# A change to a kernel

A Trainium2 kernel in raw Bass. Each change is traced through the code before it is run; then its result is given, and at the end why.

## The inputs

From the reference program:

~~~python
D_MODEL = 1024
BATCH = 1
SEQ = 512
DEPTH = 1
MEM_LEN = 256
EPS = 1e-6
POOL_WINDOWS = (2, 4, 8, 16)
POOL_GROUPS = len(POOL_WINDOWS)
POOL_GROUP_DIM = D_MODEL // 8
POOL_WIDTH = POOL_GROUPS * POOL_GROUP_DIM
MAX_WINDOW = max(POOL_WINDOWS)
SWA_HEAD_DIM = 64
SWA_HEADS = D_MODEL // SWA_HEAD_DIM
SWA_KV_HEADS = 2
SWA_GROUP = SWA_HEADS // SWA_KV_HEADS
SWA_WIDTH = SWA_HEADS * SWA_HEAD_DIM
SWA_KV_WIDTH = SWA_KV_HEADS * SWA_HEAD_DIM
WINDOW = 128
BLOCK = 128
ROPE_THETA = 10000.0
MEM_HEADS = 4
MEM_HEAD_DIM = D_MODEL // 8
MEM_WIDTH = MEM_HEADS * MEM_HEAD_DIM
N_BRANCHES = 3
IN_WIDTH = POOL_WIDTH + SWA_WIDTH + 2 * SWA_KV_WIDTH + MEM_WIDTH + N_BRANCHES * D_MODEL
PEER_HEADS = 8
N_KEYS = 128
N_EXPERTS = N_KEYS * N_KEYS
PEER_KEY_DIM = 256
PEER_HALF = PEER_KEY_DIM // 2
PEER_TOPK = 16
PEER_CHUNK = 128
NEG_INF = -1e30
kernel_name = "hybrid_pool_swa_mem_peer_block"
_drawn_inputs = setup_inputs
def setup_inputs(seed: int = 0) -> dict:
    key = jax.random.key(seed)
    ks = jax.random.split(key, 24)
    L, D = DEPTH, D_MODEL
    nrm = jax.random.normal
    x = nrm(ks[0], (BATCH, SEQ, D), jnp.float32)
    mem = nrm(ks[1], (BATCH, MEM_LEN, D), jnp.float32)
    positions = (jnp.arange(SEQ, dtype=jnp.int32)[None, :]
                 + jax.random.randint(ks[2], (BATCH, 1), 0, 1024, dtype=jnp.int32))
    return {
        "x": x,
        "mem": mem,
        "positions": positions,
        "norm1_g": 1.0 + 0.05 * nrm(ks[3], (L, D), jnp.float32),
        "mem_norm_g": 1.0 + 0.05 * nrm(ks[4], (L, D), jnp.float32),
        "w_in": nrm(ks[5], (L, D, IN_WIDTH), jnp.float32) * D ** -0.5,
        "w_pool": nrm(ks[6], (L, POOL_GROUPS, POOL_GROUP_DIM, POOL_GROUP_DIM), jnp.float32) * POOL_GROUP_DIM ** -0.5,
        "pool_scale": 1.0 + 0.1 * nrm(ks[7], (L, POOL_WIDTH), jnp.float32),
        "attn_sinks": 0.5 * nrm(ks[8], (L, SWA_HEADS), jnp.float32),
        "w_mem_kv": nrm(ks[9], (L, D, 2 * MEM_WIDTH), jnp.float32) * D ** -0.5,
        "w_branch_pool": nrm(ks[10], (L, POOL_WIDTH, D), jnp.float32) * POOL_WIDTH ** -0.5,
        "w_branch_swa": nrm(ks[11], (L, SWA_WIDTH, D), jnp.float32) * SWA_WIDTH ** -0.5,
        "w_branch_mem": nrm(ks[12], (L, MEM_WIDTH, D), jnp.float32) * MEM_WIDTH ** -0.5,
        "w_out": nrm(ks[13], (L, D, D), jnp.float32) * D ** -0.5,
        "norm2_g": 1.0 + 0.05 * nrm(ks[14], (L, D), jnp.float32),
        "peer_w_q": nrm(ks[15], (L, D, PEER_HEADS * PEER_KEY_DIM), jnp.float32) * D ** -0.5,
        "peer_sub_keys": nrm(ks[16], (L, PEER_HEADS, 2, N_KEYS, PEER_HALF), jnp.float32) * PEER_HALF ** -0.5,
        "peer_u": nrm(ks[17], (L, N_EXPERTS, D), jnp.float32) * D ** -0.5,
        "peer_v": nrm(ks[18], (L, N_EXPERTS, D), jnp.float32) * 0.5,
        "final_norm_g": 1.0 + 0.05 * nrm(ks[19], (D,), jnp.float32),
    }
def setup_inputs(seed=0):
    import zlib
    import numpy as np
    out = dict(_drawn_inputs(seed))
    spreads = {}
    factors = {'mem_norm_g': 3.722, 'attn_sinks': 8.0}
    for name, (base, spread) in spreads.items():
        noise = np.random.default_rng([zlib.crc32(name.encode()), seed]).standard_normal(out[name].shape)
        drawn = base * np.exp(spread * noise) if base else spread * noise
        out[name] = __import__('jax').numpy.asarray(drawn.astype(out[name].dtype))
    for name, factor in factors.items():
        out[name] = (out[name] * factor).astype(out[name].dtype)
    return out
~~~

## The kernel

This version passes the check below. Parts that the changes do not touch are left out, as marked.

~~~python
import math
from contextlib import ExitStack
import concourse.bass as bass
import numpy as np
from concourse import mybir
T, D, P = 512, 1024, 128
TT, KC = T // P, D // P
M = 256
MT = M // P
HEAD, WINDOW = 64, 128
POOL_WINDOWS = (2, 4, 8, 16)
PAD = max(POOL_WINDOWS)
PEER_H, TOPK, NKEYS = 8, 16, 128
HK = PEER_H * TOPK
NEXP = NKEYS * NKEYS
NI = NEXP // P
NEG = -1e30
BELOW = -3.0e38
EPS = 1e-6
S_KM, S_VM, S_K, S_V, S_POOL = 0, 4, 8, 9, 10
S_Q, S_QM, S_GATE = 14, 22, 26
GATE_CHUNKS = 5
S_OUT = S_GATE + GATE_CHUNKS * KC
S_PQ = S_OUT + KC
S_U = S_PQ + 2 * PEER_H
S_EV = S_U + NI
CHUNKS = S_EV + NI
RAW = 4
Q_ORDER = [q // 2 + 4 * (q % 2) for q in range(8)]
R_KM, R_K, R_V, R_POOL, R_Q, R_QM, R_PQ, R_U = 0, 4, 5, 6, 10, 18, 22, 38
I_PLAIN, I_GATES = 48, 64
I_SPREAD = 2
I_TAIL = NI - I_PLAIN - I_GATES
TOK_I = T // I_GATES
STAGE_T = 64
BLOCKS = T // STAGE_T
PER = STAGE_T // TOK_I
GROUP = 8
SMALLS = 6
QUARTERED = 28
AHEAD = 6
GATE_PARTS, GATE_SCALE = 2, 2.0 ** 15
def build(nc, dram, out):
    f32, f32r, f16, u32, i32 = (mybir.dt.float32, mybir.dt.float32r, mybir.dt.float16,
                                mybir.dt.uint32, mybir.dt.int32)
    ACT, ALU, AX = mybir.ActivationFunctionType, mybir.AluOpType, mybir.AxisListType
    with ExitStack() as ctx:
        arena_size = 212800
        arena = ctx.enter_context(nc.sbuf_tensor("arena", [P, arena_size], mybir.dt.uint8))
# ... lines 50 to 52 left out
            def __init__(self, at):
                self.at = at
# ... lines 55 to 63 left out
        x_sb = keep("x_sb", [TT, D])
        hT_hi = keep("hT_hi", [KC, T], f32r)
        hT_lo = keep("hT_lo", [KC, T], f32r)
        raw = keep("raw", [RAW, D])
        w_hi = keep("w_hi", [2, D], f32r)
        w_lo = keep("w_lo", [2, D], f32r)
        subkeys = keep("subkeys", [2 * PEER_H, NKEYS])
        ident = keep("ident", [P])
# ... lines 72 to 127 left out
        assert TT * 2 * 2 * WINDOW * 4 <= p.at - max(a.at, g.at)
        prob = (prob0, prob1)
        r = Place(front)
        abuf = r("abuf", [2, T])
        IF = r("IF", [TT, HK])
        JF = r("JF", [TT, HK])
        FV = r("FV", [TT, HK])
        GT = r("GT", [T])
        R1 = r("R1", [T])
        gsm = r("gsm", [TT * PEER_H])
        I2 = r("I2", [T, 2], f16)
        J2 = r("J2", [T, 2], f16)
        G2 = r("G2", [GATE_PARTS, T, 2], f16)
        eqI = r("eqI", [2, TOK_I, NKEYS], f16)
        ohJ = r("ohJ", [2, TOK_I, NKEYS], f16)
        ohI = r("ohI", [2, GATE_PARTS, TOK_I, NKEYS], f16)
        late = r.at
        sc = r("sc", [TT, 2 * PEER_H, NKEYS])
        cand = r("cand", [PEER_H, TOPK * TOPK])
        cand2 = r("cand2", [PEER_H, TOPK * TOPK])
        top = r("top", [PEER_H, 2, TOPK])
        topi = r("topi", [PEER_H, 2, TOPK], u32)
        topf = r("topf", [PEER_H, 2, TOPK])
        fin = r("fin", [PEER_H, TOPK])
        fpos = r("fpos", [HK], u32)
        fsel = r("fsel", [HK], u32)
        fself = r("fself", [HK])
        scur = cand
        scur2 = cand2
        qs = r("qs", [2, T])
        x2n = Place(late)("x2n", [TT, D])
        gstage = Place(late)("gstage", [2, NKEYS, STAGE_T])
        v = Place(late)
        a_in = v("a_in", [4, T])
        g_in = v("g_in", [2, BLOCKS, GROUP, STAGE_T])
        wf = v("wf", [2, T])
        wT_hi = v("wT_hi", [2, T], f32r)
        wT_lo = v("wT_lo", [2, T], f32r)
        gfin = v("gfin", [D])
        junk = v("junk", [D])
        bank = [ctx.enter_context(nc.psum_tensor(f"bank{b}", [P, 512], f32)) for b in range(8)]
        def mem_scores(u, n):
            return bank[2 + 2 * (u % 2) + n // 2][:, n % 2 * M:(n % 2 + 1) * M]
        def sem(name):
            return ctx.enter_context(nc.semaphore(name))
        raw_loaded = [sem(f"raw_loaded{i}") for i in range(RAW)]
        hi_ready, lo_ready, chunk_used = sem("hi_ready"), sem("lo_ready"), sem("chunk_used")
        proj_read = sem("proj_read")
# ... lines 176 to 199 left out
        spread, spread_read = sem("spread"), sem("spread_read")
        hot_ready, gate_mm, gate_read = sem("hot_ready"), sem("gate_mm"), sem("gate_read")
        a_stored = [sem("a_stored0"), sem("a_stored1")]
        g_stored = [sem("g_stored0"), sem("g_stored1")]
        a_loaded = [sem(f"a_loaded{i}") for i in range(4)]
        g_loaded = [sem(f"g_loaded{i}") for i in range(2)]
        summed = sem("summed")
        gfin_loaded = sem("gfin_loaded")
        weighted, weighted_hi, weighted_lo = sem("weighted"), sem("weighted_hi"), sem("weighted_lo")
        x3_ready, final_std, final_ready, out_stored = (sem("x3_ready"), sem("final_std"),
# ... lines 210 to 212 left out
            def __init__(self, eng, own):
                self.eng, self.own, self.value, self.made = eng, own, 0, 0
# ... lines 215 to 219 left out
        def _(sp):
# ... lines 221 to 223 left out
            def load(n, slot, fresh=False):
                if not fresh:
                    sp.wait_ge(lo_ready, n - RAW + 1)
                sp.dma_start(raw[:, slot, :], stream[bass.ds(n, 1), :, :].rearrange("n p c -> p (n c)")
                             ).then_inc(raw_loaded[slot], 16)
# ... lines 229 to 245 left out
                    load(n0 + k, k)
            for n in range(first_u // RAW * RAW, first_u):
                load(n, n % RAW)
            def store_a(i, parity):
                sp.wait_ge(proj_read, i + (R_U + 1))
                sp.dma_start(a_rows[bass.ds(i, 1), :, :].rearrange("n p c -> p (n c)"),
                             abuf[:, parity, :]).then_inc(a_stored[parity], 16)
            def store_g(block, half, piece):
                q = NI // GROUP // 4
# ... lines 255 to 336 left out
        def _(pool):
# ... lines 338 to 355 left out
            def low(n, k, pieces=1):
                pool.wait_ge(hi_ready, n + 1)
                for at in range(0, D, D // pieces):
                    cols = slice(at, at + D // pieces)
                    last = pool.tensor_tensor(w_lo[:, k % 2, cols], raw[:, k % RAW, cols],
                                              w_hi[:, k % 2, cols].bitcast(f32), ALU.subtract)
                last.then_inc(lo_ready, 1)
            with pool.Fori(0, QUARTERED - RAW + 1, RAW) as n0:
                for k in range(RAW):
                    low(n0 + k, k, pieces=4)
            with pool.Fori(QUARTERED, CHUNKS // RAW * RAW - RAW + 1, RAW) as n0:
                for k in range(RAW):
                    low(n0 + k, k)
            for n in range(CHUNKS // RAW * RAW, CHUNKS):
                low(n, n)
        @block.tensor
        def _(pe):
            passes = ((w_hi, 0), (w_hi, 1), (w_lo, 0))
            def chunk(n):
                pe.wait_ge(lo_ready, n + 1)
            def product(dst, slot, rhs, k0=0, k1=KC, r0=0, used=True, before=None):
                for k in range(k0, k1):
                    if before is not None:
                        before(k)
                    for wi, (w, low) in enumerate(passes):
                        last = pe.matmul(dst, w[:, slot, k * P:(k + 1) * P], rhs[low][:, r0 + k - k0, :],
                                         start=(k == k0 and wi == 0), stop=(k == k1 - 1 and wi == 2))
                if used:
                    last.then_inc(chunk_used, 1)
                return last
            hT = (hT_hi, hT_lo)
            memT = (memT_hi, memT_lo)
            yT = (yT_hi, yT_lo)
            def project(n, rn, rhs, cols=T, strict=False, before=None):
                chunk(n)
                if strict:
# ... lines 392 to 404 left out
            def split_ready(base):
                return lambda k: pe.wait_ge(turned_lo, base + k + 1)
# ... lines 407 to 547 left out
            def spread_sum(slot, lhs, first, final, before=None, order=range(TT)):
                for t in order:
                    if before is not None:
                        before(t)
                    for w, low_l in ((w_hi, 0), (w_lo, 0), (w_hi, 1)):
                        for half in range(2):
                            last = pe.matmul(bank[2 * t + half][:, :], lhs[low_l][:, t * P:(t + 1) * P],
                                             w[:, slot, half * 512:(half + 1) * 512],
                                             start=first and low_l == 0 and w is w_hi, stop=final and low_l == 1)
                    if final and t < TT - 1:
                        last.then_inc(summed, 1)
                last.then_inc(chunk_used, 1)
# ... lines 560 to 581 left out
            def sub_scores(c0, dc):
                b = dc % 2
                pe.wait_ge(proj_read, c0 + (R_PQ + dc + 1))
                pe.wait_ge(sub_read, c0 + (dc + 1))
                for t in range(TT):
                    last = pe.matmul(bank[2 + b][:, t * P:(t + 1) * P], qs[:, b, t * P:(t + 1) * P],
                                     subkeys[:, bass.ds(c0 + dc, 1), :], start=True, stop=True)
                last.then_inc(sub_done, 1)
# ... lines 590 to 596 left out
                sub_scores(2 * PEER_H - 2, dc)
            def experts(i0, di):
                n, rn = S_U + di, R_U + di
                chunk(n + i0)
                pe.wait_ge(proj_read, rn - 1 + i0)
                product(bank[rn % 2][:, :], n % 2, hT)
            with pe.Fori(0, I_PLAIN - I_SPREAD - 2 + 1, 2) as i0:
                for di in range(2):
                    experts(i0, di)
            pe.wait_ge(sub_read, 2 * PEER_H + 2)
            pe.wait_ge(retrieved, 1)
            for j, src in enumerate((IF, JF, FV)):
                for t in range(TT):
                    last = pe.transpose(bank[2 + j][:, t * P:(t + 1) * P], src[:, t, :], ident[:, :])
                last.then_inc(spread, 1)
            for di in range(I_SPREAD):
                experts(I_PLAIN - I_SPREAD, di)
            pe.wait_ge(spread_read, 1)
            with pe.Fori(0, I_GATES - 2 + 1, 2) as i0:
                for di in range(2):
# ... lines 617 to 627 left out
            with pe.Fori(I_PLAIN + I_GATES, NI - 1, 2) as i0:
                for di in range(2):
                    experts(i0, di)
            pe.wait_ge(gate_read, 2 * I_GATES + 2)
            def a_read(t):
                if t == 0:
                    pe.wait_ge(proj_read, R_U + NI)
            def weigh(i0, di, first=False, final=False):
                n = S_EV + di
                chunk(n + i0)
                pe.wait_ge(weighted_lo, i0 + (di + 1))
                spread_sum(n % 2, (wT_hi[:, di % 2, :], wT_lo[:, di % 2, :]), first, final,
                           before=a_read if first else None, order=(1, 2, 3, 0) if first else range(TT))
            for i in range(2):
                weigh(0, i, first=(i == 0))
            with pe.Fori(2, NI - 2 - 2 + 1, 2) as i0:
# ... lines 644 to 648 left out
        def _(act):
# ... lines 650 to 652 left out
            def split(base, loop=0):
                slot = base % RAW
                act.wait_ge(raw_loaded[slot], loop * (16 // RAW) + (base // RAW + 1) * 16)
                if base >= 2:
                    act.wait_ge(chunk_used, loop + (base - 1))
                act.activation(w_hi[:, base % 2, :], raw[:, slot, :], ACT.Copy).then_inc(hi_ready, 1)
# ... lines 659 to 681 left out
            def x_deviation(t):
                act.wait_ge(x_loaded[t], 16)
                deviation(xn, x_sb, t, 2 + t)
# ... lines 685 to 762 left out
            def outputs_high(row, made):
                act.wait_ge(attended, made)
                act.activation(yT_hi[:, row, :], bank[1][:, :], ACT.Copy).then_inc(y_hi, 1)
# ... lines 766 to 823 left out
            def gelu(i0, di):
                base = S_U + di
                split(base + 2, loop=i0)
                act.wait_ge(chunk_used, base + 1 + i0)
                if not (isinstance(i0, int) and i0 + di < 2):
                    act.wait_ge(a_stored[di % 2], (i0 + (di - di % 2)) * 8)
                act.activation(abuf[:, di % 2, :], bank[(R_U + di) % 2][:, :],
                               ACT.Gelu_apprx_tanh).then_inc(proj_read, 1)
            for i in range(4):
                gelu(0, i)
# ... lines 834 to 836 left out
            act.wait_ge(shifted, 1)
            act.activation(FV[:, :, :], FV[:, :, :], ACT.Exp).then_inc(exp_final, 1)
            for di in range(4):
                gelu(I_PLAIN - 4, di)
            act.sem_inc(gate_read, 2)
            def gates_out(i0, first=False):
                for half in range(2):
                    if not first:
                        act.wait_ge(g_stored[half], i0 * (4 * 16 // (2 * PER)))
                    for k in range(PER):
                        di = half * PER + k
                        gelu(i0 + I_PLAIN, di)
                        for b in range(2):
                            act.wait_ge(gate_mm, i0 * 2 + (2 * di + b + 1))
                            t0 = k * TOK_I + b * TOK_I // 2
                            act.activation(gstage[:, half, :, t0:t0 + TOK_I // 2].rearrange("p i t -> p t i"),
                                           bank[2 + b][:, :].rearrange("p (t i) -> p t i", i=NKEYS),
                                           ACT.Copy, scale=1.0 / GATE_SCALE).then_inc(gate_read, 1)
            gates_out(0, first=True)
            with act.Fori(2 * PER, I_GATES - 2 * PER + 1, 2 * PER) as i0:
                gates_out(i0)
            def weigh_high(i0, di):
                act.wait_ge(weighted, i0 + (di + 1))
                act.activation(wT_hi[:, di % 2, :], wf[:, di % 2, :], ACT.Copy).then_inc(weighted_hi, 1)
            with act.Fori(I_PLAIN + I_GATES, NI - 7, 4) as i0:
                for di in range(4):
                    gelu(i0, di)
            for di in range(4):
                if di == 3:
                    weigh_high(0, 0)
                gelu(NI - 4, di)
            with act.Fori(0, NI - 4 - 4 + 1, 4) as i0:
                for di in range(4):
                    weigh_high(i0, di + 1)
                    split(S_EV + di + 2, loop=i0)
            for i in range(NI - 4, NI - 1):
                weigh_high(0, i + 1)
                if i < NI - 2:
                    split(S_EV + i + 2)
# ... lines 876 to 881 left out
        def _(dve):
# ... lines 883 to 887 left out
            def normalise(dst, src, t, col):
                dve.tensor_scalar(dst[:, t, :], src[:, t, :], rstd[:, col:col + 1], None, ALU.mult).then_inc(normed, 1)
# ... lines 890 to 1082 left out
            def best(src, spare, vals, inds):
                for s_, v_ in zip(src, vals):
                    dve.max(v_[:, 0:8], s_)
                dve.drain()
                for s_, z_, v_, i_ in zip(src, spare, vals, inds):
                    dve.max_index(i_[:, 0:8], v_[:, 0:8], s_)
                    dve.match_replace(z_, v_[:, 0:8], s_, BELOW)
                dve.drain()
                for z_, v_ in zip(spare, vals):
                    dve.max(v_[:, 8:16], z_)
                dve.drain()
                for z_, v_, i_ in zip(spare, vals, inds):
                    dve.max_index(i_[:, 8:16], v_[:, 8:16], z_)
                dve.drain()
            with dve.Fori(0, TT) as t:
                scur4 = scur[:, :, :].rearrange("p h (q n) -> p (h q) n", q=2)
                dve.tensor_copy(scur4.unsqueeze(1), sc[:, bass.ds(t, 1), :, :])
                dve.drain()
                best([s1(scur, h, q) for h, q in halves], [s1(scur2, h, q) for h, q in halves],
                     [top[:, h, q, :] for h, q in halves], [topi[:, h, q, :] for h, q in halves])
                dve.tensor_copy(topf[:, :, :, :], topi[:, :, :, :])
                grid = [P, PEER_H, TOPK, TOPK]
                dve.tensor_tensor(cand[:, :, :].rearrange(all2, a=TOPK),
                                  top[:, :, 0, :].unsqueeze(3).broadcast_to(grid),
                                  top[:, :, 1, :].unsqueeze(2).broadcast_to(grid), ALU.add)
                dve.drain()
                best([hrow(cand, h) for h in range(PEER_H)], [hrow(cand2, h) for h in range(PEER_H)],
                     [hrow(fin, h) for h in range(PEER_H)],
                     [fpos[:, h * TOPK:(h + 1) * TOPK] for h in range(PEER_H)])
                dve.tensor_tensor(FV[:, bass.ds(t, 1), :].rearrange("p a (h k) -> p (a h) k", h=PEER_H), fin[:, :, :],
                                  fin[:, :, 0:1].broadcast_to([P, PEER_H, TOPK]), ALU.subtract)
                for q, dst in ((0, IF), (1, JF)):
                    if q == 0:
# ... lines 1116 to 1119 left out
                        dve.drain()
                    dve.tensor_copy(fself[:, :], fsel[:, :])
                    dve.drain()
                    flat = [P, HK, TOPK]
                    pick = cand[:, :, :].rearrange("p h (k a) -> p (h k) a", a=TOPK)
                    dve.tensor_tensor(pick, fself[:, :].unsqueeze(2).broadcast_to(flat),
                                      iota_k[:, :].unsqueeze(1).broadcast_to(flat), ALU.is_equal)
                    dve.drain()
                    pick4 = cand[:, :, :].rearrange(all2, a=TOPK)
                    dve.tensor_tensor(pick4, pick4, topf[:, :, q, :].unsqueeze(2).broadcast_to(grid), ALU.mult)
                    dve.drain()
                    dve.tensor_reduce(dst[:, bass.ds(t, 1), :].rearrange("p a n -> p (a n)"), pick,
                                      AX.X, ALU.add)
                    dve.drain()
            dve.drain().then_inc(shifted, 1)
            dve.wait_ge(exp_final, 1)
            rows3 = FV[:, :, :].rearrange("p t (h k) -> p (t h) k", k=TOPK)
            step(dve.reduce_sum(gsm[:, :], rows3, AX.X))
            step(dve.reciprocal(gsm[:, :], gsm[:, :]))
            dve.tensor_tensor(rows3, rows3, gsm[:, :].unsqueeze(2).broadcast_to([P, TT * PEER_H, TOPK]),
                              ALU.mult).then_inc(retrieved, 1)
            dve.wait_ge(spread, 3)
            def pairs(src):
                return src.unsqueeze(2).broadcast_to([P, T, 2])
            dve.tensor_copy(I2[:, :, :], pairs(bank[2][:, :]))
            dve.tensor_copy(J2[:, :, :], pairs(bank[3][:, :]))
            dve.tensor_scalar(G2[:, 0, :, :], pairs(bank[4][:, :]), GATE_SCALE, None, ALU.mult)
            dve.tensor_scalar(GT[:, :], bank[4][:, :], GATE_SCALE, None, ALU.mult).then_inc(spread_read, 1)
            dve.wait_ge(spread_read, 1)
            step(dve.tensor_tensor(R1[:, :], GT[:, :], G2[:, 0, :, 0], ALU.subtract))
            step(dve.tensor_copy(G2[:, 1, :, :], pairs(R1[:, :])))
# ... lines 1151 to 1153 left out
            def one_hots(i0, di, first=False):
                toks = bass.ds(i0 * TOK_I + di * TOK_I, TOK_I)
                def over_keys(src):
                    return src.unsqueeze(2).broadcast_to(keys)
                dve.tensor_tensor(eqI[:, di, :, :].rearrange(wide, e=2), ramp, over_keys(I2[:, toks, :]), ALU.is_equal)
                if not first:
                    dve.wait_ge(gate_mm, i0 * 2 + (2 * di - 2))
                dve.tensor_tensor(ohJ[:, di, :, :].rearrange(wide, e=2), ramp, over_keys(J2[:, toks, :]), ALU.is_equal)
                dve.drain()
                for q in range(GATE_PARTS):
                    last = dve.tensor_tensor(ohI[:, di, q, :, :].rearrange(wide, e=2),
                                             eqI[:, di, :, :].rearrange(wide, e=2),
                                             over_keys(G2[:, q, toks, :]), ALU.mult)
                last.then_inc(hot_ready, 1)
            for di in range(2):
                one_hots(0, di, first=True)
            with dve.Fori(2, I_GATES - 2 + 1, 2) as i0:
                for di in range(2):
                    one_hots(i0, di)
            def weigh(i0, di, first=False):
                dve.wait_ge(a_loaded[di % 4], i0 * 4 + (di // 4 + 1) * 16)
                if di % GROUP == 0:
                    dve.wait_ge(g_loaded[di // GROUP], i0 + 16)
                if not first:
                    dve.wait_ge(chunk_used, i0 + (S_EV + di - 1))
                tiles = "p (b t) -> p b t"
                dve.tensor_tensor(wf[:, di % 2, :].rearrange(tiles, b=BLOCKS),
                                  a_in[:, di % 4, :].rearrange(tiles, b=BLOCKS),
                                  g_in[:, di // GROUP, :, di % GROUP, :], ALU.mult).then_inc(weighted, 1)
                dve.wait_ge(weighted_hi, i0 + (di + 1))
                dve.tensor_tensor(wT_lo[:, di % 2, :], wf[:, di % 2, :], wT_hi[:, di % 2, :].bitcast(f32),
                                  ALU.subtract).then_inc(weighted_lo, 1)
            for i in range(16):
                weigh(0, i, first=(i < 2))
            with dve.Fori(16, NI - 15, 16) as i0:
                for di in range(16):
                    weigh(i0, di)
            dve.wait_ge(gfin_loaded, 16)
            for t in range(TT):
                if t < TT - 1:
                    dve.wait_ge(summed, TT - 1 + t + 1)
                else:
                    dve.wait_ge(chunk_used, CHUNKS)
                for half in range(2):
                    cols = slice(half * 512, (half + 1) * 512)
# ... lines 1199 to 1205 left out
def layout(inputs):
# ... lines 1207 to 1210 left out
    k0 = q0 + swa_w
# ... lines 1212 to 1214 left out
    def cols(w, idx):
        w = w[:, idx]
        return w.reshape(-1, P, P).transpose(1, 0, 2).reshape(P, -1)
    chunks = [cols(w_kv, slice(h * P, (h + 1) * P)) for h in range(4)]
# ... lines 1219 to 1232 left out
    chunks += list(f("w_out")[0].reshape(KC, P, D))
    chunks += [cols(f("peer_w_q")[0], slice(c * P, (c + 1) * P)) for c in range(2 * PEER_H)]
    u = f("peer_u")[0].reshape(NI, P, KC, P).transpose(0, 3, 2, 1).reshape(NI, P, D)
    stream = np.concatenate([np.stack(chunks), u, f("peer_v")[0].reshape(NI, P, D)], axis=0)
    assert stream.shape == (CHUNKS, P, D)
    half = HEAD // 2
    inv = (10000.0 ** (-np.arange(half, dtype=np.float64) / half)).astype(np.float32)
    sign = np.where(np.arange(P) % HEAD < half, -1.0, 1.0).astype(np.float32)
# ... lines 1241 to 1248 left out
        "freq": freq,
        "subkeys": f("peer_sub_keys")[0].reshape(2 * PEER_H, NKEYS, P).transpose(2, 0, 1),
        "gfin": f("final_norm_g").reshape(1, D),
    }
def kernel(**inputs):
    import concourse.bacc as _bacc
    from concourse.bass_utils import run_bass_kernel_spmd as _run
    nc = _bacc.Bacc("TRN2", target_bir_lowering=False, num_devices=1)
    arrays, dram = {}, {}
    for name, a in layout(inputs).items():
        arrays[name] = np.ascontiguousarray(a)
        dram[name] = nc.dram_tensor(name, arrays[name].shape, mybir.dt.from_np(arrays[name].dtype),
                                    kind="ExternalInput").ap()
    for name, shape in (("a", (NI, P, T)),
                        ("g", (NI // GROUP, P, BLOCKS, GROUP * STAGE_T))):
        dram[name] = nc.dram_tensor(name + "_rows", shape, mybir.dt.float32, kind="Internal").ap()
    out = nc.dram_tensor("out", (T, D), mybir.dt.float32, kind="ExternalOutput").ap()
    build(nc, dram, out)
    r = _run(nc, [arrays], core_ids=[0])
    return r.results[0]["out"].reshape(1, T, D)
~~~

## The check

Each version is built for the chip and then run in the instruction-level simulator with its race detector on. The run must end, and the outputs must be finite and agree with the reference within bounds. A version can fail by a data race, a semaphore race, a deadlock, NaN or inf, wrong values, a read of memory that it has not written, or a refusal by the build. The simulator fills memory that was never written with NaN and refuses most reads of bytes that still belong to an earlier tile.

## Change 1, to the kernel above

~~~diff
--- before.py
+++ after.py
@@ -7,6 +7,8 @@
 TT, KC = T // P, D // P
 M = 256
 MT = M // P
+TD = T - P
+DENSE = slice(P, T)
 HEAD, WINDOW = 64, 128
 POOL_WINDOWS = (2, 4, 8, 16)
 PAD = max(POOL_WINDOWS)
@@ -28,17 +30,33 @@
 RAW = 4
 Q_ORDER = [q // 2 + 4 * (q % 2) for q in range(8)]
 R_KM, R_K, R_V, R_POOL, R_Q, R_QM, R_PQ, R_U = 0, 4, 5, 6, 10, 18, 22, 38
-I_PLAIN, I_GATES = 48, 64
+I_PLAIN, I_GATES = 64, 48
 I_SPREAD = 2
 I_TAIL = NI - I_PLAIN - I_GATES
-TOK_I = T // I_GATES
-STAGE_T = 64
-BLOCKS = T // STAGE_T
+TOK_I = TD // I_GATES
+STAGE_T = 48
+BLOCKS = TD // STAGE_T
 PER = STAGE_T // TOK_I
 GROUP = 8
 SMALLS = 6
 QUARTERED = 28
 AHEAD = 6
+SLOTS = 8
+TOP_DOTS, TAIL_DOTS = 12, 12
+GATE_DOTS0 = (TT - 1) * TOP_DOTS
+LATE_DOTS0 = GATE_DOTS0 + I_GATES + TAIL_DOTS
+GELU_I = 28
+GATHER_C = 14
+def late_dots(i):
+    if i < GELU_I - 2:
+        return min(HK, LATE_DOTS0 + (i + 1) * 4 // 3)
+    return min(2 * HK, HK + max(0, i - GELU_I + 1) * 4 // 3)
+def gather_after(g):
+    if g < GATE_DOTS0:
+        return GATHER_C + 2 + g * 13 // 10
+    if g < LATE_DOTS0:
+        return I_PLAIN + g - GATE_DOTS0 - SLOTS + 2
+    return NI - 4 + next(i for i in range(NI) if late_dots(i) > g)
 GATE_PARTS, GATE_SCALE = 2, 2.0 ** 15
 def build(nc, dram, out):
     f32, f32r, f16, u32, i32 = (mybir.dt.float32, mybir.dt.float32r, mybir.dt.float16,
@@ -128,20 +146,18 @@
         assert TT * 2 * 2 * WINDOW * 4 <= p.at - max(a.at, g.at)
         prob = (prob0, prob1)
         r = Place(front)
-        abuf = r("abuf", [2, T])
+        abuf = r("abuf", [2, TD])
         IF = r("IF", [TT, HK])
         JF = r("JF", [TT, HK])
         FV = r("FV", [TT, HK])
-        GT = r("GT", [T])
-        R1 = r("R1", [T])
-        gsm = r("gsm", [TT * PEER_H])
-        I2 = r("I2", [T, 2], f16)
-        J2 = r("J2", [T, 2], f16)
-        G2 = r("G2", [GATE_PARTS, T, 2], f16)
-        eqI = r("eqI", [2, TOK_I, NKEYS], f16)
-        ohJ = r("ohJ", [2, TOK_I, NKEYS], f16)
-        ohI = r("ohI", [2, GATE_PARTS, TOK_I, NKEYS], f16)
+        asel = r("asel", [HK])
+        wsel = r("wsel", [HK])
+        idx = r("idx", [2, HK], u32)
+        x2n = Place(r.at)("x2n", [TT, D])
+        gain2 = Place(r.at + 4 * TT * D)("gain2", [D])
+        rows = r("rows", [SLOTS, D])
         late = r.at
+        assert late <= y.at
         sc = r("sc", [TT, 2 * PEER_H, NKEYS])
         cand = r("cand", [PEER_H, TOPK * TOPK])
         cand2 = r("cand2", [PEER_H, TOPK * TOPK])
@@ -152,20 +168,30 @@
         fpos = r("fpos", [HK], u32)
         fsel = r("fsel", [HK], u32)
         fself = r("fself", [HK])
-        scur = cand
         scur2 = cand2
         qs = r("qs", [2, T])
-        x2n = Place(late)("x2n", [TT, D])
-        gstage = Place(late)("gstage", [2, NKEYS, STAGE_T])
+        o = Place(late)
+        GT = o("GT", [TD])
+        R1 = o("R1", [TD])
+        gsm = o("gsm", [TT * PEER_H])
+        I2 = o("I2", [TD, 2], f16)
+        J2 = o("J2", [TD, 2], f16)
+        G2 = o("G2", [GATE_PARTS, TD, 2], f16)
+        eqI = o("eqI", [2, TOK_I, NKEYS], f16)
+        ohJ = o("ohJ", [2, TOK_I, NKEYS], f16)
+        ohI = o("ohI", [2, GATE_PARTS, TOK_I, NKEYS], f16)
+        gstage = o("gstage", [2, NKEYS, STAGE_T])
         v = Place(late)
-        a_in = v("a_in", [4, T])
+        a_in = v("a_in", [4, TD])
         g_in = v("g_in", [2, BLOCKS, GROUP, STAGE_T])
-        wf = v("wf", [2, T])
-        wT_hi = v("wT_hi", [2, T], f32r)
-        wT_lo = v("wT_lo", [2, T], f32r)
+        wf = v("wf", [2, TD])
+        wT_hi = v("wT_hi", [2, TD], f32r)
+        wT_lo = v("wT_lo", [2, TD], f32r)
         gfin = v("gfin", [D])
         junk = v("junk", [D])
-        bank = [ctx.enter_context(nc.psum_tensor(f"bank{b}", [P, 512], f32)) for b in range(8)]
+        both01 = ctx.enter_context(nc.psum_tensor("both01", [P, 1024], f32))
+        bank = [both01[:, 0:512], both01[:, 512:1024]]
+        bank += [ctx.enter_context(nc.psum_tensor(f"bank{b}", [P, 512], f32)) for b in range(2, 8)]
         def mem_scores(u, n):
             return bank[2 + 2 * (u % 2) + n // 2][:, n % 2 * M:(n % 2 + 1) * M]
         def sem(name):
@@ -203,6 +229,9 @@
         g_stored = [sem("g_stored0"), sem("g_stored1")]
         a_loaded = [sem(f"a_loaded{i}") for i in range(4)]
         g_loaded = [sem(f"g_loaded{i}") for i in range(2)]
+        gain2_loaded, ids_ready, dotted, selected = (sem("gain2_loaded"), sem("ids_ready"), sem("dotted"),
+                                                     sem("selected"))
+        gathered = [sem(f"gathered{i}") for i in range(SLOTS)]
         summed = sem("summed")
         gfin_loaded = sem("gfin_loaded")
         weighted, weighted_hi, weighted_lo = sem("weighted"), sem("weighted_hi"), sem("weighted_lo")
@@ -246,6 +275,8 @@
                     load(n0 + k, k)
             for n in range(first_u // RAW * RAW, first_u):
                 load(n, n % RAW)
+            sp.wait_ge(chunk_used, S_OUT)
+            sp.dma_start(gain2[:, :], dram["gain2"].broadcast_to([P, D])).then_inc(gain2_loaded, 16)
             def store_a(i, parity):
                 sp.wait_ge(proj_read, i + (R_U + 1))
                 sp.dma_start(a_rows[bass.ds(i, 1), :, :].rearrange("n p c -> p (n c)"),
@@ -363,11 +394,26 @@
             with pool.Fori(0, QUARTERED - RAW + 1, RAW) as n0:
                 for k in range(RAW):
                     low(n0 + k, k, pieces=4)
-            with pool.Fori(QUARTERED, CHUNKS // RAW * RAW - RAW + 1, RAW) as n0:
+            with pool.Fori(QUARTERED, S_U // RAW * RAW - RAW + 1, RAW) as n0:
                 for k in range(RAW):
                     low(n0 + k, k)
-            for n in range(CHUNKS // RAW * RAW, CHUNKS):
+            for n in range(S_U // RAW * RAW, S_U):
                 low(n, n)
+            table = dram["stream"].rearrange("n p c -> (n p) c")
+            def gather(g):
+                if g == 0:
+                    pool.wait_ge(ids_ready, 1)
+                if g >= SLOTS:
+                    pool.wait_ge(dotted, g - SLOTS + 1)
+                pool.indirect_dma_start(rows[:, g % SLOTS, :], None, table,
+                                        bass.IndirectOffsetOnAxis(idx[:, g // HK, g % HK:g % HK + 1], 0)
+                                        ).then_inc(gathered[g % SLOTS], 16)
+            g = 0
+            for c in range(2 * NI):
+                low(S_U + c, S_U + c)
+                while g < 2 * HK and gather_after(g) <= c:
+                    gather(g)
+                    g += 1
         @block.tensor
         def _(pe):
             passes = ((w_hi, 0), (w_hi, 1), (w_lo, 0))
@@ -383,6 +429,17 @@
                 if used:
                     last.then_inc(chunk_used, 1)
                 return last
+            def dense_product(dst, n, slot):
+                pe.wait_ge(hi_ready, n + 1)
+                for k in range(KC):
+                    for low in range(2):
+                        pe.matmul(dst, w_hi[:, slot, k * P:(k + 1) * P], hT[low][:, k, DENSE],
+                                  start=(k == 0 and low == 0), stop=False)
+                pe.wait_ge(lo_ready, n + 1)
+                for k in range(KC):
+                    last = pe.matmul(dst, w_lo[:, slot, k * P:(k + 1) * P], hT_hi[:, k, DENSE],
+                                     start=False, stop=(k == KC - 1))
+                last.then_inc(chunk_used, 1)
             hT = (hT_hi, hT_lo)
             memT = (memT_hi, memT_lo)
             yT = (yT_hi, yT_lo)
@@ -597,17 +654,16 @@
                 sub_scores(2 * PEER_H - 2, dc)
             def experts(i0, di):
                 n, rn = S_U + di, R_U + di
-                chunk(n + i0)
                 pe.wait_ge(proj_read, rn - 1 + i0)
-                product(bank[rn % 2][:, :], n % 2, hT)
+                dense_product(bank[6 + rn % 2][:, 0:TD], n + i0, n % 2)
             with pe.Fori(0, I_PLAIN - I_SPREAD - 2 + 1, 2) as i0:
                 for di in range(2):
                     experts(i0, di)
             pe.wait_ge(sub_read, 2 * PEER_H + 2)
             pe.wait_ge(retrieved, 1)
             for j, src in enumerate((IF, JF, FV)):
-                for t in range(TT):
-                    last = pe.transpose(bank[2 + j][:, t * P:(t + 1) * P], src[:, t, :], ident[:, :])
+                for t in range(1, TT):
+                    last = pe.transpose(bank[2 + j][:, (t - 1) * P:t * P], src[:, t, :], ident[:, :])
                 last.then_inc(spread, 1)
             for di in range(I_SPREAD):
                 experts(I_PLAIN - I_SPREAD, di)
@@ -629,15 +685,35 @@
                 for di in range(2):
                     experts(i0, di)
             pe.wait_ge(gate_read, 2 * I_GATES + 2)
-            def a_read(t):
-                if t == 0:
-                    pe.wait_ge(proj_read, R_U + NI)
             def weigh(i0, di, first=False, final=False):
-                n = S_EV + di
-                chunk(n + i0)
+                n, slot = S_EV + di, di % 2
+                assert S_EV % 2 == 0
+                def both(t, lhs, w, start=False, stop=False):
+                    for half in range(2):
+                        last = pe.matmul(bank[2 * t + half][:, :], lhs[:, slot, (t - 1) * P:t * P],
+                                         w[:, slot, half * 512:(half + 1) * 512], start=start, stop=stop)
+                    return last
+                pe.wait_ge(hi_ready, n + i0 + 1)
+                pe.wait_ge(weighted_hi, i0 + (di + 1))
+                for t in range(1, TT):
+                    if first and t == TT - 1:
+                        pe.wait_ge(proj_read, R_U + NI)
+                    both(t, wT_hi, w_hi, start=first)
                 pe.wait_ge(weighted_lo, i0 + (di + 1))
-                spread_sum(n % 2, (wT_hi[:, di % 2, :], wT_lo[:, di % 2, :]), first, final,
-                           before=a_read if first else None, order=(1, 2, 3, 0) if first else range(TT))
+                if not final:
+                    for t in range(1, TT):
+                        both(t, wT_lo, w_hi)
+                    pe.wait_ge(lo_ready, n + i0 + 1)
+                    for t in range(1, TT):
+                        last = both(t, wT_hi, w_lo)
+                else:
+                    pe.wait_ge(lo_ready, n + i0 + 1)
+                    for t in range(1, TT):
+                        both(t, wT_lo, w_hi)
+                        last = both(t, wT_hi, w_lo, stop=True)
+                        if t < TT - 1:
+                            last.then_inc(summed, 1)
+                last.then_inc(chunk_used, 1)
             for i in range(2):
                 weigh(0, i, first=(i == 0))
             with pe.Fori(2, NI - 2 - 2 + 1, 2) as i0:
@@ -827,7 +903,7 @@
                 act.wait_ge(chunk_used, base + 1 + i0)
                 if not (isinstance(i0, int) and i0 + di < 2):
                     act.wait_ge(a_stored[di % 2], (i0 + (di - di % 2)) * 8)
-                act.activation(abuf[:, di % 2, :], bank[(R_U + di) % 2][:, :],
+                act.activation(abuf[:, di % 2, :], bank[6 + (R_U + di) % 2][:, 0:TD],
                                ACT.Gelu_apprx_tanh).then_inc(proj_read, 1)
             for i in range(4):
                 gelu(0, i)
@@ -839,22 +915,22 @@
             for di in range(4):
                 gelu(I_PLAIN - 4, di)
             act.sem_inc(gate_read, 2)
-            def gates_out(i0, first=False):
+            def gates_out(b0, first=False):
                 for half in range(2):
                     if not first:
-                        act.wait_ge(g_stored[half], i0 * (4 * 16 // (2 * PER)))
+                        act.wait_ge(g_stored[half], b0 * (4 * 16))
                     for k in range(PER):
                         di = half * PER + k
-                        gelu(i0 + I_PLAIN, di)
+                        gelu(b0 * (2 * PER) + I_PLAIN, di)
                         for b in range(2):
-                            act.wait_ge(gate_mm, i0 * 2 + (2 * di + b + 1))
+                            act.wait_ge(gate_mm, b0 * (4 * PER) + (2 * di + b + 1))
                             t0 = k * TOK_I + b * TOK_I // 2
                             act.activation(gstage[:, half, :, t0:t0 + TOK_I // 2].rearrange("p i t -> p t i"),
                                            bank[2 + b][:, :].rearrange("p (t i) -> p t i", i=NKEYS),
                                            ACT.Copy, scale=1.0 / GATE_SCALE).then_inc(gate_read, 1)
             gates_out(0, first=True)
-            with act.Fori(2 * PER, I_GATES - 2 * PER + 1, 2 * PER) as i0:
-                gates_out(i0)
+            with act.Fori(1, BLOCKS // 2) as b0:
+                gates_out(b0)
             def weigh_high(i0, di):
                 act.wait_ge(weighted, i0 + (di + 1))
                 act.activation(wT_hi[:, di % 2, :], wf[:, di % 2, :], ACT.Copy).then_inc(weighted_hi, 1)
@@ -865,10 +941,16 @@
                 if di == 3:
                     weigh_high(0, 0)
                 gelu(NI - 4, di)
-            with act.Fori(0, NI - 4 - 4 + 1, 4) as i0:
+            def weigh_four(i0):
                 for di in range(4):
                     weigh_high(i0, di + 1)
                     split(S_EV + di + 2, loop=i0)
+            with act.Fori(0, GELU_I - 4 + 1, 4) as i0:
+                weigh_four(i0)
+            act.wait_ge(dotted, HK)
+            act.activation(asel[:, :], asel[:, :], ACT.Gelu_apprx_tanh).then_inc(selected, 1)
+            with act.Fori(GELU_I, NI - 4 - 4 + 1, 4) as i0:
+                weigh_four(i0)
             for i in range(NI - 4, NI - 1):
                 weigh_high(0, i + 1)
                 if i < NI - 2:
@@ -1094,22 +1176,35 @@
                 for z_, v_, i_ in zip(spare, vals, inds):
                     dve.max_index(i_[:, 8:16], v_[:, 8:16], z_)
                 dve.drain()
-            with dve.Fori(0, TT) as t:
-                scur4 = scur[:, :, :].rearrange("p h (q n) -> p (h q) n", q=2)
-                dve.tensor_copy(scur4.unsqueeze(1), sc[:, bass.ds(t, 1), :, :])
-                dve.drain()
-                best([s1(scur, h, q) for h, q in halves], [s1(scur2, h, q) for h, q in halves],
+            dve.wait_ge(proj_read, R_U)
+            dve.wait_ge(gain2_loaded, 16)
+            dve.tensor_tensor(both01[:, :], x2n[:, 0, :], gain2[:, :], ALU.mult)
+            def expert_dot(k0, dk):
+                slot = dk % SLOTS
+                dve.wait_ge(gathered[slot], k0 * (16 // SLOTS) + (dk // SLOTS + 1) * 16)
+                dve.scalar_tensor_tensor(out=rows[:, slot, :], in0=rows[:, slot, :], scalar=1.0, in1=both01[:, :],
+                                         op0=ALU.mult, op1=ALU.mult, accum_out=asel[:, bass.ds(k0 + dk, 1)]
+                                         ).then_inc(dotted, 1)
+            grid = [P, PEER_H, TOPK, TOPK]
+            flat = [P, HK, TOPK]
+            pick = cand[:, :, :].rearrange("p h (k a) -> p (h k) a", a=TOPK)
+            pick4 = cand[:, :, :].rearrange(all2, a=TOPK)
+            def retrieve(t, dots):
+                srow = lambda h, q: sc[:, t, 2 * h + q, :]
+                best([srow(h, q) for h, q in halves], [s1(scur2, h, q) for h, q in halves],
                      [top[:, h, q, :] for h, q in halves], [topi[:, h, q, :] for h, q in halves])
                 dve.tensor_copy(topf[:, :, :, :], topi[:, :, :, :])
-                grid = [P, PEER_H, TOPK, TOPK]
-                dve.tensor_tensor(cand[:, :, :].rearrange(all2, a=TOPK),
-                                  top[:, :, 0, :].unsqueeze(3).broadcast_to(grid),
+                dve.tensor_tensor(pick4, top[:, :, 0, :].unsqueeze(3).broadcast_to(grid),
                                   top[:, :, 1, :].unsqueeze(2).broadcast_to(grid), ALU.add)
                 dve.drain()
+                for k in dots[:len(dots) // 3]:
+                    expert_dot(0, k)
                 best([hrow(cand, h) for h in range(PEER_H)], [hrow(cand2, h) for h in range(PEER_H)],
                      [hrow(fin, h) for h in range(PEER_H)],
                      [fpos[:, h * TOPK:(h + 1) * TOPK] for h in range(PEER_H)])
-                dve.tensor_tensor(FV[:, bass.ds(t, 1), :].rearrange("p a (h k) -> p (a h) k", h=PEER_H), fin[:, :, :],
+                for k in dots[len(dots) // 3:len(dots) * 2 // 3]:
+                    expert_dot(0, k)
+                dve.tensor_tensor(FV[:, t, :].rearrange("p (h k) -> p h k", h=PEER_H), fin[:, :, :],
                                   fin[:, :, 0:1].broadcast_to([P, PEER_H, TOPK]), ALU.subtract)
                 for q, dst in ((0, IF), (1, JF)):
                     if q == 0:
@@ -1120,17 +1215,24 @@
                         dve.drain()
                     dve.tensor_copy(fself[:, :], fsel[:, :])
                     dve.drain()
-                    flat = [P, HK, TOPK]
-                    pick = cand[:, :, :].rearrange("p h (k a) -> p (h k) a", a=TOPK)
                     dve.tensor_tensor(pick, fself[:, :].unsqueeze(2).broadcast_to(flat),
                                       iota_k[:, :].unsqueeze(1).broadcast_to(flat), ALU.is_equal)
                     dve.drain()
-                    pick4 = cand[:, :, :].rearrange(all2, a=TOPK)
                     dve.tensor_tensor(pick4, pick4, topf[:, :, q, :].unsqueeze(2).broadcast_to(grid), ALU.mult)
                     dve.drain()
-                    dve.tensor_reduce(dst[:, bass.ds(t, 1), :].rearrange("p a n -> p (a n)"), pick,
-                                      AX.X, ALU.add)
+                    dve.tensor_reduce(dst[:, t, :], pick, AX.X, ALU.add)
                     dve.drain()
+                for k in dots[len(dots) * 2 // 3:]:
+                    expert_dot(0, k)
+            retrieve(0, [])
+            for q, first_row in enumerate((CHUNKS * P, S_EV * P)):
+                dve.tensor_scalar(fself[:, :], IF[:, 0, :], float(P), float(first_row), ALU.mult, ALU.add)
+                dve.drain()
+                dve.tensor_tensor(idx[:, q, :], fself[:, :], JF[:, 0, :], ALU.add)
+                dve.drain()
+            dve.sem_inc(ids_ready, 1)
+            for t in range(1, TT):
+                retrieve(t, range((t - 1) * TOP_DOTS, t * TOP_DOTS))
             dve.drain().then_inc(shifted, 1)
             dve.wait_ge(exp_final, 1)
             rows3 = FV[:, :, :].rearrange("p t (h k) -> p (t h) k", k=TOPK)
@@ -1140,11 +1242,11 @@
                               ALU.mult).then_inc(retrieved, 1)
             dve.wait_ge(spread, 3)
             def pairs(src):
-                return src.unsqueeze(2).broadcast_to([P, T, 2])
-            dve.tensor_copy(I2[:, :, :], pairs(bank[2][:, :]))
-            dve.tensor_copy(J2[:, :, :], pairs(bank[3][:, :]))
-            dve.tensor_scalar(G2[:, 0, :, :], pairs(bank[4][:, :]), GATE_SCALE, None, ALU.mult)
-            dve.tensor_scalar(GT[:, :], bank[4][:, :], GATE_SCALE, None, ALU.mult).then_inc(spread_read, 1)
+                return src.unsqueeze(2).broadcast_to([P, TD, 2])
+            dve.tensor_copy(I2[:, :, :], pairs(bank[2][:, 0:TD]))
+            dve.tensor_copy(J2[:, :, :], pairs(bank[3][:, 0:TD]))
+            dve.tensor_scalar(G2[:, 0, :, :], pairs(bank[4][:, 0:TD]), GATE_SCALE, None, ALU.mult)
+            dve.tensor_scalar(GT[:, :], bank[4][:, 0:TD], GATE_SCALE, None, ALU.mult).then_inc(spread_read, 1)
             dve.wait_ge(spread_read, 1)
             step(dve.tensor_tensor(R1[:, :], GT[:, :], G2[:, 0, :, 0], ALU.subtract))
             step(dve.tensor_copy(G2[:, 1, :, :], pairs(R1[:, :])))
@@ -1155,21 +1257,25 @@
                 toks = bass.ds(i0 * TOK_I + di * TOK_I, TOK_I)
                 def over_keys(src):
                     return src.unsqueeze(2).broadcast_to(keys)
-                dve.tensor_tensor(eqI[:, di, :, :].rearrange(wide, e=2), ramp, over_keys(I2[:, toks, :]), ALU.is_equal)
+                dve.tensor_tensor(eqI[:, di % 2, :, :].rearrange(wide, e=2), ramp, over_keys(I2[:, toks, :]), ALU.is_equal)
                 if not first:
                     dve.wait_ge(gate_mm, i0 * 2 + (2 * di - 2))
-                dve.tensor_tensor(ohJ[:, di, :, :].rearrange(wide, e=2), ramp, over_keys(J2[:, toks, :]), ALU.is_equal)
+                dve.tensor_tensor(ohJ[:, di % 2, :, :].rearrange(wide, e=2), ramp, over_keys(J2[:, toks, :]), ALU.is_equal)
                 dve.drain()
                 for q in range(GATE_PARTS):
-                    last = dve.tensor_tensor(ohI[:, di, q, :, :].rearrange(wide, e=2),
-                                             eqI[:, di, :, :].rearrange(wide, e=2),
+                    last = dve.tensor_tensor(ohI[:, di % 2, q, :, :].rearrange(wide, e=2),
+                                             eqI[:, di % 2, :, :].rearrange(wide, e=2),
                                              over_keys(G2[:, q, toks, :]), ALU.mult)
                 last.then_inc(hot_ready, 1)
-            for di in range(2):
-                one_hots(0, di, first=True)
-            with dve.Fori(2, I_GATES - 2 + 1, 2) as i0:
-                for di in range(2):
+            for di in range(SLOTS):
+                one_hots(0, di, first=(di < 2))
+                expert_dot(0, GATE_DOTS0 + di)
+            with dve.Fori(SLOTS, I_GATES - SLOTS + 1, SLOTS) as i0:
+                for di in range(SLOTS):
                     one_hots(i0, di)
+                    expert_dot(i0, GATE_DOTS0 + di)
+            for k in range(TAIL_DOTS):
+                expert_dot(0, GATE_DOTS0 + I_GATES + k)
             def weigh(i0, di, first=False):
                 dve.wait_ge(a_loaded[di % 4], i0 * 4 + (di // 4 + 1) * 16)
                 if di % GROUP == 0:
@@ -1183,15 +1289,36 @@
                 dve.wait_ge(weighted_hi, i0 + (di + 1))
                 dve.tensor_tensor(wT_lo[:, di % 2, :], wf[:, di % 2, :], wT_hi[:, di % 2, :].bitcast(f32),
                                   ALU.subtract).then_inc(weighted_lo, 1)
-            for i in range(16):
-                weigh(0, i, first=(i < 2))
-            with dve.Fori(16, NI - 15, 16) as i0:
-                for di in range(16):
-                    weigh(i0, di)
+            def value_dot(k):
+                g = HK + k
+                slot = g % SLOTS
+                dve.wait_ge(gathered[slot], (g // SLOTS + 1) * 16)
+                dve.wait_ge(dotted, g)
+                if k == 0:
+                    last = dve.tensor_scalar(both01[:, :], rows[:, slot, :], wsel[:, 0:1], None, ALU.mult)
+                else:
+                    last = dve.scalar_tensor_tensor(out=both01[:, :], in0=rows[:, slot, :], scalar=wsel[:, k:k + 1],
+                                                    in1=both01[:, :], op0=ALU.mult, op1=ALU.add)
+                last.then_inc(dotted, 1)
+            dots = LATE_DOTS0
+            for i in range(NI):
+                weigh(i // 16 * 16, i % 16, first=(i < 2))
+                if i == GELU_I:
+                    dve.wait_ge(selected, 1)
+                    step(dve.tensor_tensor(wsel[:, :], asel[:, :], FV[:, 0, :], ALU.mult))
+                while dots < late_dots(i):
+                    if dots < HK:
+                        expert_dot(0, dots)
+                    else:
+                        value_dot(dots - HK)
+                    dots += 1
+            assert dots == 2 * HK
             dve.wait_ge(gfin_loaded, 16)
-            for t in range(TT):
+            dve.wait_ge(dotted, 2 * HK)
+            dve.tensor_tensor(x_sb[:, 0, :], x_sb[:, 0, :], both01[:, :], ALU.add).then_inc(x3_ready, 1)
+            for t in range(1, TT):
                 if t < TT - 1:
-                    dve.wait_ge(summed, TT - 1 + t + 1)
+                    dve.wait_ge(summed, TT - 1 + t)
                 else:
                     dve.wait_ge(chunk_used, CHUNKS)
                 for half in range(2):
@@ -1233,8 +1360,9 @@
     chunks += list(f("w_out")[0].reshape(KC, P, D))
     chunks += [cols(f("peer_w_q")[0], slice(c * P, (c + 1) * P)) for c in range(2 * PEER_H)]
     u = f("peer_u")[0].reshape(NI, P, KC, P).transpose(0, 3, 2, 1).reshape(NI, P, D)
-    stream = np.concatenate([np.stack(chunks), u, f("peer_v")[0].reshape(NI, P, D)], axis=0)
-    assert stream.shape == (CHUNKS, P, D)
+    stream = np.concatenate([np.stack(chunks), u, f("peer_v")[0].reshape(NI, P, D),
+                             f("peer_u")[0].reshape(NI, P, D)], axis=0)
+    assert stream.shape == (CHUNKS + NI, P, D)
     half = HEAD // 2
     inv = (10000.0 ** (-np.arange(half, dtype=np.float64) / half)).astype(np.float32)
     sign = np.where(np.arange(P) % HEAD < half, -1.0, 1.0).astype(np.float32)
@@ -1249,6 +1377,7 @@
         "freq": freq,
         "subkeys": f("peer_sub_keys")[0].reshape(2 * PEER_H, NKEYS, P).transpose(2, 0, 1),
         "gfin": f("final_norm_g").reshape(1, D),
+        "gain2": f("norm2_g")[0].reshape(1, D),
     }
 def kernel(**inputs):
     import concourse.bacc as _bacc
@@ -1259,7 +1388,7 @@
         arrays[name] = np.ascontiguousarray(a)
         dram[name] = nc.dram_tensor(name, arrays[name].shape, mybir.dt.from_np(arrays[name].dtype),
                                     kind="ExternalInput").ap()
-    for name, shape in (("a", (NI, P, T)),
+    for name, shape in (("a", (NI, P, TD)),
                         ("g", (NI // GROUP, P, BLOCKS, GROUP * STAGE_T))):
         dram[name] = nc.dram_tensor(name + "_rows", shape, mybir.dt.float32, kind="Internal").ap()
     out = nc.dram_tensor("out", (T, D), mybir.dt.float32, kind="ExternalOutput").ap()
~~~

### Trace

1. Hunks in order.
- Constants: TD=384; I_PLAIN 64, I_GATES 48, TOK_I 8, STAGE_T 48, BLOCKS 8, PER 6; the dot and gather schedule.
- Arena: x2n and gain2 under rows; sc onward at `late`; one-hots and gstage in a new Place o.
- PSUM: banks 0 and 1 become both01.
- Semaphores: gain2_loaded, ids_ready, dotted, selected, gathered[8].
- SP: gain2 load. Pool: unrolled low plus gathers.
- PE: experts into banks 6/7 over 384 columns, three transposes per source, weigh reordered over t=1..3.
- ACT: gates_out by b0; GELU of asel.
- DVE: retrieve unrolled, idx, dots, value sums, tile 0 added separately.
- Host: peer_u appended naturally to stream; gain2; a_rows width TD.

2. Indices. S_OUT=26+40=66, S_PQ=74, S_U=90, S_EV=218, CHUNKS=346. The u rows start at 346*128=44288, and `f("peer_u")[0].reshape(NI, P, D)` sits exactly there. The v rows start at 218*128=27904. The largest index is 60671, exact in fp32. idx is written from IF and JF with drains, then `dve.sem_inc(ids_ready, 1)`; Pool waits for it at g=0. The data path is closed.

3. Space. From r's start: abuf 3072, IF/JF/FV 6144, asel+wsel 1024, idx 1024, giving 11264. x2n runs to 27648, gain2 to 31744, rows from 11264 to 44032=late. r ends near 102400. o adds at least 1536+1536+128+1536+1536+3072+4096+4096+8192+49152=74880, ending at 118912 or above. That leaves front at most 93888 within 212800. The printed keeps total 90624, and the remaining keeps are in omitted lines. The total cannot be formed, so this risk stays open, with at most 3264 bytes for the unseen small buffers.

4. Does gain2 or x2n overwrite something still in use? Rows and gain2 lie below late, and `assert late <= y.at` bounds them; y's layout is left out. The gain2 load follows every `load(n)` below first_u, whose lo_ready waits come through hi_ready and split's chunk_used. It also has `sp.wait_ge(chunk_used, S_OUT)`. x2n has moved lower, and its old neighbours are in left-out code. Reading of x2n[0] and gain2 for both01 precedes ids_ready on DVE, with drains between, so gathers cannot overwrite them early.

5. PSUM. both01 is first written after `dve.wait_ge(proj_read, R_U)`, 38 reads, covering projections through PQ. Experts use 6/7, sub_scores 2/3, transposes 2/3/4, weigh banks 2..7. At t=3 the first weigh waits for `R_U + NI`, so banks 6/7 are drained of GELU reads. Gate banks 2/3 are covered by gate_read ≥ 98. Nothing printed on PE touches 0/1 afterwards. A [P,1024] fp32 operand crosses two banks on DVE; the one-bank limit in the Trainium skill is for a matmul output. expert_dot and value_dot each take one PSUM tensor input (in1=both01), within its rule of at most one for VectorE.

6. Row slots. gather(8) waits dotted≥1, so dot 0 has released slot 0; gather(39) waits dotted≥32; gather(255) waits 248. Each dot waits its own slot's count: g=36 has slot 4 and value (4+1)*16=80. In the Fori, i0=8, di=0: 8*2+80=96, the sixth gather of slot 4, g=44. Correct. One gather per slot is in flight, so no mixed increments.

7. Can Pool and DVE block each other before I_PLAIN? gather(35) is at c=16+45=61. ACT has run GELUs 0..59 before `act.wait_ge(shifted, 1)` if the omitted loop fills up to I_PLAIN-4, splitting up to S_U+61. PE runs experts 0..61 before `retrieved`. So low(S_U+61) completes and gather 35 is issued, which dot 35 in retrieve(3) needs. It is exact but closes. Gathers 36..39 also fall at c≤61 and wait at most dotted≥32, available from issued gathers.

8. Gate phase: gather 36+d comes at c=58+d for the later ones, ahead of expert 64+d. Tail gathers 84..95 come at c=106..117; weigh_high(0,0) blocks ACT only before GELU 127. Late: g=96 at c=124, needing the split from GELU 122. For g tied to weigh i, c=124+i needs chunk S_EV-4+i, split after weigh_high(i-5); no cycle. late_dots is 97 at i=0, 128 at 23, 129 at 28, 256 by 123, so the final assert holds.

9. `selected`. ACT's first loop runs i0=0..24 and ends after weigh_high(28). DVE weigh(28) supplies weighted=29, receives weighted_hi, issues its lo, then waits selected. ACT then needs dotted≥128, reached at i=23. No deadlock. wsel is ordered by step. Value dot k waits `dotted, g`, so the read-modify-write of both01 is ordered on DVE, and value_dot 0 follows dot 127.

10. Gates. b0=1..3 gives experts 64+12*b0, multiples of 4, so split's slots and counts match. g_stored waits b0*64, four pieces of 16 per block, consistent with the old i0*4 at 16. gate_mm waits b0*24+2di+b+1: last is 72+24=96=2*48. one_hots at i=8 waits 14, releasing slot 0 after block 6. The store_g body and its SP loop are partly left out.

11. o against v. a_in now covers GT..J2 and g_in covers one-hots, not just gstage. The reload lines are left out. If they follow all g stores, those stores follow ACT gate reads, which follow gate_mm, hence the PE reads and earlier DVE one-hots. That chain would cover the new overlap. a_loaded/g_loaded order DVE's wf and wT_lo writes after gstage use.

12. PE products. dense_product waits hi_ready, then lo_ready, and starts the bank once at k=0, low=0; DENSE is tokens 128..511, matching 0:TD. weigh starts each of six banks once, at i=0, with wT_hi·w_hi, and adds wT_lo·w_hi and wT_hi·w_lo. Slot reuse: DVE waits chunk_used S_EV+i-1, chunk i-2 finished. Transposed token columns are (t-1)*P, so GT, I2 and J2 align with TD.

13. Tail. summed has 3 from w_out; t=1 waits 4, t=2 waits 5, t=3 waits CHUNKS. Tile 0 waits dotted≥256 and adds both01 to x_sb, with one x3_ready. Whether the loop raises x3_ready once per t is in omitted lines. best reads sc rows directly and replaces into cand2, leaving sc intact; cand is written only after best's drain.

14. No printed fault remains. The riskiest new access is the gather into rows over x2n and gain2, then slot reuse; `pool.wait_ge(ids_ready, 1)` and `pool.wait_ge(dotted, g - SLOTS + 1)` close it. Remaining doubt is in arena space and unseen SP and final lines. The forecast is a pass.

Verdict before the run: it passes the check (chance of passing: 73 in 100).

### Result

The version passed the check. It also gave the right result on a Trainium2 chip.

## Why change 1 passed

A near version failed with a data race:

~~~text
RaceCondition: Single-core race (core 0)
WRITE(rows_115) without proper synchronization with prior op WRITE(rows_115) which is DVE instruction #690, but this WRITE is only synchronized with DVE instructions through #689. The current op is SDMA packets on SWDGE queue 0 (qPoolDynamic) engines 0,1,2,3,4,5,6,7,8,9,10,11,12,13,14,15 (#12 on engine 0).
[cut]
~~~

From that version to this one:

~~~diff
--- before.py
+++ after.py
@@ -1198,10 +1198,10 @@
                                   top[:, :, 1, :].unsqueeze(2).broadcast_to(grid), ALU.add)
                 dve.drain()
-                for k in dots[0::3]:
+                for k in dots[:len(dots) // 3]:
                     expert_dot(0, k)
                 best([hrow(cand, h) for h in range(PEER_H)], [hrow(cand2, h) for h in range(PEER_H)],
                      [hrow(fin, h) for h in range(PEER_H)],
                      [fpos[:, h * TOPK:(h + 1) * TOPK] for h in range(PEER_H)])
-                for k in dots[1::3]:
+                for k in dots[len(dots) // 3:len(dots) * 2 // 3]:
                     expert_dot(0, k)
                 dve.tensor_tensor(FV[:, t, :].rearrange("p (h k) -> p h k", h=PEER_H), fin[:, :, :],
@@ -1223,5 +1223,5 @@
                     dve.tensor_reduce(dst[:, t, :], pick, AX.X, ALU.add)
                     dve.drain()
-                for k in dots[2::3]:
+                for k in dots[len(dots) * 2 // 3:]:
                     expert_dot(0, k)
             retrieve(0, [])
~~~

The likeliest place to break is reuse of the eight `rows` slots. `dotted` counts completed dots without naming them. `pool.wait_ge(dotted, g - SLOTS + 1)` therefore frees the right slot only if the dots run in ascending order; that rule comes from the code.

Here `dots[:len(dots) // 3]` and its two companions cut each twelve into consecutive fours. Count 5 then means dots 0 to 4 are done, so gather 12 may overwrite slot 4.

In the near version, `dots[0::3]`, `dots[1::3]` and `dots[2::3]` run 0, 3, 6, 9, then 1, 4, 7, 10, then 2, 5, 8, 11. Count 5 there means 0, 3, 6, 9, 1, while slot 4 belongs to dot 4, the very next one. That fits the message: the write is synchronized through DVE #689 but not #690. The pair is likely gather 12 and dot 4, since the message prints `rows_115` and packet #12, not a slot.

Gather 9 is wrong in the same way. It needs only `dotted` 2, and dot 9 waits for it before dot 1 runs, so dot 1 finds slot 1 overwritten. The effect on values was not run.

The trace in hindsight. Step 6 decided it: gather 8 waits for 1, gather 39 for 32, gather 255 for 248, and the waits in `gathered` are correct. It took "dot 0 has released slot 0" from the count, however, and never walked the three slices of `dots` to show ascending order, which is the point the near version breaks.

Step 3 could not form the arena total, and steps 4, 7, 10, 11 and 13 rested partly on left-out lines (y's place, the GELU loop, `store_g`, the reloads, `x3_ready`). The pass settles these for the simulator run. The separately reported right result on a chip shows that run gave correct output.

To carry over. When one counting semaphore frees ring slots by number, as `dotted` does for `rows`, list the consumers' actual issue order, including any slices or strides, and check that each count names the consumer of the slot being refilled.
